# A change to a kernel

A Trainium2 kernel in Tile. Each change is traced through the code before it is run; then its result is given, and at the end why.

## The inputs

From the reference program:

~~~python
D_MODEL = 1024
BATCH = 1
SEQ = 256
DEPTH = 2
GRID_W = 64
CTX_LEN = 256
HEAD_DIM = 64
ROPE_BASE = 10000.0
EPS = 1e-6
NEG_INF = -1e30
ATTN_SCALE = HEAD_DIM ** -0.5
Q_BLOCK = 128
CHUNK = 128
A_GROUPS = 4
A_GROUP_DIM = 128
A_WIDTH = A_GROUPS * A_GROUP_DIM
B_HEADS = 4
B_QK_WIDTH = 2 * B_HEADS * HEAD_DIM
B_V_DIM = 2 * HEAD_DIM
B_V_WIDTH = B_HEADS * B_V_DIM
KV_START = 2 * A_WIDTH + B_QK_WIDTH
EVEN_IN = 2 * A_WIDTH + 2 * B_QK_WIDTH + B_V_WIDTH
EVEN_OUT = A_WIDTH + B_V_WIDTH
C_HEADS = 16
C_KV_HEADS = 4
C_GROUP = C_HEADS // C_KV_HEADS
WINDOW = 128
C_Q_WIDTH = C_HEADS * HEAD_DIM
C_KV_WIDTH = C_KV_HEADS * HEAD_DIM
C_IN = C_Q_WIDTH + 2 * C_KV_WIDTH
FFN_HIDDEN = ((8 * D_MODEL + 3 * 256 - 1) // (3 * 256)) * 256
N_EVEN = (DEPTH + 1) // 2
N_ODD = DEPTH // 2
CHUNK_2 = 64
SWA_HEADS = 8
SWA_KV_HEADS = 2
SWA_GROUP = SWA_HEADS // SWA_KV_HEADS
SWA_WINDOW = 128
SWA_WIN_CHUNKS = (SWA_WINDOW + CHUNK_2 - 1) // CHUNK_2
RWKV_HEADS = 4
RWKV_W_RANK = 64
def setup_inputs(seed=0):
    out = dict(first_inputs(seed))
    for name, value in second_inputs(seed + 1).items():
        if name != "x":
            out[name + "_2"] = value
    return out
def setup_inputs(seed=0):
    import zlib
    import numpy as np
    out = dict(_drawn_inputs(seed))
    spreads = {}
    factors = {'norm1_g': 4.962,
     'norm2_g': 4.889,
     'sgu_b': 2.839,
     'diff_lq1': 8.0,
     'diff_lk1': 2.965,
     'diff_lq2': 2.913,
     'diff_subln_g': 6.918,
     'odd_sink': 8.0,
     'swa_sinks_2': 8.0,
     'rwkv_w_up_2': 4.546,
     'rwkv_a0_2': 8.0,
     'rwkv_k_k_2': 6.424,
     'rwkv_k_a_2': 4.824,
     'rwkv_gn_g_2': 5.117,
     'rwkv_gn_b_2': 8.0,
     'gate_bias_2': 4.828,
     'router_b_2': 5.618}
    for name, (base, spread) in spreads.items():
        noise = np.random.default_rng([zlib.crc32(name.encode()), seed]).standard_normal(out[name].shape)
        drawn = base * np.exp(spread * noise) if base else spread * noise
        out[name] = __import__('jax').numpy.asarray(drawn.astype(out[name].dtype))
    for name, factor in factors.items():
        out[name] = (out[name] * factor).astype(out[name].dtype)
    return out
~~~

## The kernel

This version passes the check below. Parts that the changes do not touch are left out, as marked.

~~~python
import math
from contextlib import ExitStack
import numpy as np
import concourse.bass as bass
import concourse.tile as tile
from concourse import mybir
from concourse._compat import with_exitstack
F32 = mybir.dt.float32
F32R = mybir.dt.float32r
BF16 = mybir.dt.bfloat16
I32 = mybir.dt.int32
AF = mybir.ActivationFunctionType
OP = mybir.AluOpType
AX = mybir.AxisListType
PSUM = bass.MemoryType.PSUM
P = 128
D = 1024
KD = 8
NEG = -1e30
PRI = 300
def host_constants():
# ... lines 22 to 46 left out
    c["iota"] = np.broadcast_to(k + 1, (P, P)) * 1.0
# ... lines 48 to 53 left out
    for name, a in c.items():
        a = np.ascontiguousarray(a, dtype=np.float32)
        off[name] = (n, a.shape[1])
        cols.append(a)
        n += a.shape[1]
# ... lines 59 to 69 left out
class Net:
    def __init__(self, ctx, tc, a, out, dump=None):
# ... lines 72 to 77 left out
        self.pm = ctx.enter_context(tc.tile_pool(name="mi", bufs=4, space=PSUM))
# ... lines 79 to 89 left out
        self.x = self.cp.tile([P, 2, D], F32, name="xstate")
# ... lines 91 to 113 left out
        t = pool.tile([P, n], F32, name=name, tag=tag or name, **({"bufs": bufs} if bufs else {}))
# ... lines 115 to 118 left out
    def mi(self):
        return self.pm.tile([P, 512], F32, name="mi", tag="mi")
    @staticmethod
# ... lines 122 to 163 left out
    def extend(self, *rings):
        self.more_rings, self.turns = list(rings), {}
    def ring(self, tag, shape, dt):
        own = 3 if tag == "raw" else 4
        rings = [(self.wp, own)] + [(pool, more[tag]) for pool, more in self.more_rings if tag in more]
        i = self.turns[tag] = self.turns.get(tag, -1) + 1
        i %= sum(n for _, n in rings)
        for pool, n in rings:
            if i < n:
                return pool.tile(shape, dt, name=tag, tag=tag, bufs=n)
            i -= n
    def prefetch(self, w, c0, cw, n=1):
        for key, args in self.plan(w, c0, cw)[:n]:
            self.ahead.append((key, self.wload(*args)))
    def wload(self, src, n, cw, f0):
# ... lines 179 to 189 stand in the diff
            self.nlo += 1
            e = nc.gpsimd if self.lo_pool and self.nlo % self.lo_pool == 0 else nc.vector
            e.tensor_tensor(out=lo, in0=s, in1=hi.bitcast(F32), op=OP.subtract)
            a = f0 + c
# ... lines 194 to 210 stand in the diff
                    v = view[:, j:j + m, c0:c0 + cw]
                    out.append((repr(v), (v, m * cw, cw, (k + j) * cw)))
            k += nk
        return out
    def pieces(self, w, c0, cw, pre=None):
        behind = []
        for i, (key, args) in enumerate(self.plan(w, c0, cw)):
            if pre and i == 2:
                behind = [self.made]
            if self.ahead:
                was, parts = self.ahead.pop(0)
                assert was == key, (was, key)
            else:
                with ExitStack() as es:
                    for ins in [*behind, self.behind] if i < 3 else ():
                        if ins is not None:
                            es.enter_context(self.tc.issue_after(ins.ins))
                    parts = self.wload(*args)
            if i == 0 and pre:
                with self.tc.high_priority(offset=PRI):
                    behind = [pre()]
                behind.append(self.closed)
                self.made, self.closed = behind[0], None
            yield parts
    @staticmethod
    def cut(cw):
        n = -(-cw // 512)
        step = 512 if cw > 1024 else -(-cw // n)
        step += step % 2
        return [(b, min(step, cw - b)) for b in range(0, cw, step)]
    def gemm_tok(self, lhs, w, c0, cw, toks, evac, tail=1, head=1, pre=None, nxt=None):
        nc = self.nc
        K = sum(v.shape[1] for v in w)
        banks = self.cut(cw)
        ps = {(t, b): self.acc() for t in toks for b, _ in banks}
        held, done = {t: [] for t in toks}, dict.fromkeys(toks, 0)
        n = len(self.plan(w, c0, cw))
        todo = pre and list(toks[1:])
        for i, parts in enumerate(self.pieces(w, c0, cw, pre is not None and (lambda: pre(toks[0])))):
            upto = i if i == n - 1 else -1 if i < min(head, n) - 1 else min(i, n - tail - 1)
            if i == n - 1 and nxt is not None:
                self.prefetch(*nxt)
            for t in toks:
                held[t].append(parts)
                m = i + 1 if t == toks[0] else upto + 1
                mine, done[t] = sum(held[t][done[t]:m], []), max(m, done[t])
                if not mine:
                    continue
                left = len(mine) * len(banks)
                for b, bw in banks:
                    for k, ca, cb, hi, lo in mine:
                        if todo and upto >= 0 and left == len(mine) * len(banks) // 2:
                            with self.tc.high_priority(offset=PRI):
                                self.made = pre(todo.pop(0))
                        left -= 1
                        c, m = max(b, ca), min(b + bw, cb) - max(b, ca)
                        if m <= 0:
                            continue
                        xh, xl = lhs(k, t)
                        o = ps[t, b][:, c - b:c - b + m]
                        nc.tensor.matmul(o, xh, hi(c, m), start=k == 0, stop=False)
                        nc.tensor.matmul(o, xh, lo(c, m), start=False, stop=False)
                        nc.tensor.matmul(o, xl, hi(c, m), start=False, stop=k == K - 1 and c + m == b + bw)
                    if i == n - 1:
                        with self.tc.high_priority(offset=PRI):
                            evac(t, b, bw, ps[t, b][:, :bw])
                if upto < 0 and todo:
                    with self.tc.high_priority(offset=PRI):
                        self.made = pre(todo.pop(0))
                self.step(self.bgn * sum(cb - ca for _, ca, cb, *_ in mine) / 2048 / len(toks))
    def gemm_feat(self, rhs, w, c0, cw, evac, pre=None):
        nc = self.nc
        K = sum(v.shape[1] for v in w)
# ... lines 284 to 286 left out
        todo = self.plan(w, c0, cw)
        for i, parts in enumerate(self.pieces(w, c0, cw)):
            held += parts
            if pre is not None and i < min(2, len(todo)) - 1:
                continue
            for n0, n1 in ((0, 512),) if pre is None else ((0, 256), (256, 512)):
                if pre is not None:
                    with self.tc.high_priority(offset=PRI):
                        pre(n0 // 256)
                for b in range(nb):
# ... lines 297 to 303 left out
                    if i == len(todo) - 1 and n1 == 512:
                        evac(b, ps[b])
            held, pre = [], None
            self.step(self.bgn)
    def split(self, hi, lo, src, eng=None):
        if eng is None:
            self.nc.scalar.copy(hi, src)
        else:
            eng.tensor_copy(hi, src)
        return self.nc.vector.tensor_tensor(out=lo, in0=src, in1=hi.bitcast(F32), op=OP.subtract)
# ... lines 314 to 318 left out
    def to_feat(self, z, K, hi, lo, affine=None, turned=None):
        nc = self.nc
        for k0 in range(0, K, 4):
# ... lines 322 to 324 left out
            if affine is not None:
                xt = self.sp.tile([P, 512], F32, name="xt", tag="xt", bufs=3)
                v = xt[:, :m * P].rearrange("p (k n) -> p k n", k=m)
                for j in range(m):
                    sc, sh = affine(k0 + j)
                    if k0 % 8:
                        nc.scalar.activation(v[:, j], src[:, j], AF.Identity, scale=sc, bias=0.0 if sh is None else sh)
                    elif sh is None:
# ... lines 333 to 336 left out
            last = self.split(hi[:, k0:k0 + m], lo[:, k0:k0 + m], src, nc.vector if affine is not None and k0 % 8 == 0 else None)
        return last
    def rms_sum(self, ss, src, h, junk):
        sl = slice(h * 512, h * 512 + 512)
        self.nc.scalar.activation(junk, src[:, sl], AF.Square, accum_out=ss[:, h:h + 1])
    def rms_end(self, ss, src, out, eps=1e-6):
        nc = self.nc
        v = self.sp.tile([P, 3], F32, name="rv", tag="rv")
        nc.vector.tensor_scalar(out=v[:, 0:1], in0=ss[:, 0:1], scalar1=ss[:, 1:2], scalar2=D * eps, op0=OP.add, op1=OP.add)
        nc.vector.tensor_scalar(out=v[:, 1:3], in0=self.quart[:, 1:3], scalar1=v[:, 0:1], scalar2=None, op0=OP.mult)
        return nc.vector.tensor_scalar(out=out, in0=src, scalar1=self.rsqrt1(v), scalar2=math.sqrt(D), op0=OP.mult, op1=OP.mult)
# ... lines 348 to 353 left out
    def close_rms(self, hs, gate, z):
        ss = {}
        def ev(t, b, bw, ps, c0=0):
            b += c0
            self.residual(hs[t], slice(b, b + bw), ps, gate(t))
# ... lines 359 to 410 left out
    def ada(self, l, s, norm=None):
# ... lines 412 to 415 left out
        for h in range(2):
            ps = self.mi()
            for g in range(2):
                raw = self.ring("raw", [P, 2048], F32)
                v = raw.rearrange("p (k n) -> p k n", k=4)
                i = nc.sync.dma_start(v, w[:, 4 * g:4 * g + 4, s * D + h * 512:s * D + h * 512 + 512])
# ... lines 422 to 431 left out
            nc.scalar.copy(mod, ps)
            pf = self.mi()
            rw = slice(64 * h, 64 * h + 64)
# ... lines 435 to 438 left out
            if norm is not None:
# ... lines 440 to 443 left out
    def later(self, *gens, front=False):
        self.bg = [*gens, *self.bg] if front else [*self.bg, *gens]
        return gens[-1]
    def step(self, n=1):
# ... lines 448 to 454 left out
    def finish(self, upto=None):
        while self.bg and (upto is None or any(g is upto for g in self.bg)):
            self.step()
    def gate_rows(self, l, s, c, out):
# ... lines 459 to 461 left out
        nc.gpsimd.dma_start(out, d.rearrange("(o p) k -> o (p k)", o=1).broadcast_to([P, D]))
# ... lines 463 to 476 left out
    def residual(self, h, sl, ps, g):
        nc = self.nc
        nc.vector.tensor_tensor(out=ps, in0=ps, in1=g[:, sl], op=OP.mult)
        nc.vector.tensor_tensor(out=h[:, sl], in0=h[:, sl], in1=ps, op=OP.add)
    def modulated(self, zs, sc, sh, xh, xl):
        def pre(t, turned=None):
            c, sl = t // 2, slice(t * P, t * P + P)
            return self.to_feat(zs[t], KD, xh[:, :, sl], xl[:, :, sl], lambda k: (sc[:, k, c:c + 1], sh[:, k, c:c + 1]), turned)
# ... lines 485 to 488 left out
    def z4(self, name):
        return self.zp.tile([P, D], F32, name=name, tag="s4", bufs=4)
    def block1_layer0(self, ctxs):
# ... lines 492 to 494 left out
        with ExitStack() as es:
            pool = es.enter_context(tc.tile_pool(name="l0", reuse_waits="tile", bufs=1))
            self.t2n = 2
            s8 = lambda shape, name, dt=F32: pool.tile(shape, dt, name=name, tag="s8", bufs=6)
# ... lines 499 to 501 left out
            self.later(self.ada(0, 0), self.ada(0, 1, "norm1_g"))
            self.step(4)
            self.in_turn(hs[0], xin[:P, :])
            self.step(2)
# ... lines 506 to 512 left out
            def pre(t):
# ... lines 514 to 518 left out
                if t < 3:
                    zs.append(self.rms_z(hs[t + 1], self.z4("z")))
# ... lines 521 to 523 left out
            def proj(c0, name, **kw):
                o = s8([P, 4, 512], name)
                def ev(t, b, bw, ps):
                    if t % 2:
                        nc.scalar.copy(o[:, t, :], ps)
                    else:
                        nc.vector.tensor_copy(o[:, t, :], ps)
                self.gemm_tok(lhs, w, c0, 512, toks, ev, **kw)
# ... lines 532 to 546 left out
            self.later(self.ada(0, 2), self.ada(0, 3), self.ada(0, 4, "norm2_g"), self.ada(0, 5))
# ... lines 548 to 551 left out
            self.later(heads_T(q, qT), front=True)
# ... lines 553 to 555 left out
            self.later(heads_T(kk, kT), front=True)
# ... lines 557 to 563 left out
            def scores(t, h):
                kb0, nkb = (0, 4) if t < 2 else (2, 2)
                nk = nkb * P
# ... lines 567 to 570 left out
                ss = [self.mi()[:, :nk] for i in range(2)]
                for i in range(2):
                    r = slice(64 * i, 64 * i + 64)
                    nc.tensor.matmul(ss[i], qT[r, h, t * P:(t + 1) * P], kT[r, h, kb0 * P:kb0 * P + nk],
# ... lines 575 to 578 left out
                for i in range(2):
                    nc.scalar.activation(pr[:, i, :nk], ss[i], AF.Exp, bias=mx[:, i:i + 1], scale=0.125,
# ... lines 581 to 584 left out
                nc.vector.scalar_tensor_tensor(out=pr[:, 0, :nk], in0=pr[:, 1, :nk], scalar=r1, in1=pr[:, 0, :nk],
                                               op0=OP.mult, op1=OP.add)
                nc.vector.reciprocal(z[:, 0:1], z[:, 0:1])
            def turn(t, h):
                kb0, nkb = (0, 4) if t < 2 else (2, 2)
                nk = nkb * P
# ... lines 591 to 595 left out
                nc.scalar.copy(aT[:, :nk], pt[:, :nk])
                state[t, h] = aT, z
            def values(t, h):
# ... lines 599 to 617 left out
                on.append(o)
            self.later(self.staged([((lambda t=t, h=h: scores(t, h)), (lambda: None), (lambda t=t, h=h: turn(t, h)),
# ... lines 620 to 629 left out
            def sgu_norm():
# ... lines 631 to 645 left out
                for t in toks:
# ... lines 647 to 652 left out
                    pg = self.mi()
                    for g in range(4):
                        nc.tensor.matmul(pg[:, g * P:(g + 1) * P], sgw[:, g, :], v[:, t, g * P:(g + 1) * P], start=True, stop=True)
                    nc.vector.tensor_tensor(out=v[:, t].rearrange("p (g n) -> p g n", g=4),
                                            in0=pg.rearrange("p (g n) -> p g n", g=4),
                                            in1=sgb.unsqueeze(2).to_broadcast([P, 4, P]), op=OP.add)
                    yield
            self.later(sgu_norm())
# ... lines 661 to 663 left out
            gbt = s8([P, 2, D], "gbt")
# ... lines 665 to 667 left out
            for t in toks:
                sl = slice(t * P, t * P + P)
# ... lines 670 to 676 left out
            for t in toks:
                sl = slice(t * P, t * P + P)
# ... lines 679 to 691 left out
        with tc.tile_pool(name="f0", reuse_waits="tile", bufs=1) as pool:
# ... lines 693 to 728 left out
    def swiglu_tok(self, lhs_in, w_g, w_u, w_o, ncol, pool, evac, toks=(0, 1), pre=None, nxt=None):
# ... lines 730 to 735 left out
        for c0, cw in chunks:
# ... lines 737 to 744 left out
            for t in toks:
                sl = (slice(None), slice(c0 // P, c0 // P + kc), slice(t * P, t * P + P))
# ... lines 747 to 749 left out
        self.gemm_tok(lhs, [w_o(c0, cw) for c0, cw in chunks], 0, D, toks, evac, tail=3, nxt=nxt)
    def block1_layer1(self, ctxs):
        nc, a, tc = self.nc, self.a, self.tc
        hs = [self.x[:, 0], self.x[:, 1]]
        with tc.tile_pool(name="l1", reuse_waits="tile", bufs=1) as pool:
# ... lines 755 to 815 left out
    def block1_ffn1(self):
        nc, a, tc = self.nc, self.a, self.tc
        hs = [self.x[:, 0], self.x[:, 1]]
        with tc.tile_pool(name="f1", reuse_waits="tile", bufs=1) as pool:
# ... lines 820 to 825 left out
            xp = self.xparts()
            self.mix_consts()
            self.load_vec(0)
            self.swiglu_tok(
# ... lines 830 to 834 left out
                nxt=(self.w_in(0), 768, 1024))
            self.extend()
    def attend(self, H, nk, q, k, v, masks, nsink, o, pool, ps_s, ps_t, extra=None):
# ... lines 838 to 890 left out
        def values(g, hs, last):
# ... lines 892 to 910 left out
            for h0 in range(0, H, 8):
                n = min(8, H - h0)
                sl = slice(h0 * 64, (h0 + n) * 64)
# ... lines 914 to 926 left out
        per = 4
# ... lines 928 to 944 left out
    def swa(self, L, p, pool):
# ... lines 946 to 949 left out
        for i in range(2):
            qT.append(pool.tile([P, 2, 256], F32, name="qTs", tag="qT", bufs=4))
# ... lines 952 to 999 left out
    def dsa(self, L, p, pool):
# ... lines 1001 to 1020 left out
        for t in range(2):
            nk = (t + 1) * P
# ... lines 1023 to 1039 left out
            nc.vector.tensor_tensor(out=sc[:, t * P:nk], in0=sc[:, t * P:nk], in1=self.mchunk, op=OP.add)
            for n in range(8):
                m8 = pool.tile([P, 8], F32, name="m8", tag="m8", bufs=2)
                nc.vector.max(out=m8, in_=sc[:, :nk])
                nc.vector.match_replace(out=sc[:, :nk], in_to_replace=m8, in_values=sc[:, :nk], imm_value=-2e30)
# ... lines 1045 to 1047 left out
            nc.vector.tensor_scalar(out=sm[:, :nk], in0=sc[:, :nk], scalar1=-2e30, scalar2=NEG, op0=OP.not_equal,
                                    op1=OP.mult)
            items += self.attend(4, nk, lambda h, t=t: qT[row(h), h // 2, t * P:(t + 1) * P],
                                 lambda h, nk=nk: [kT[row(h), 0, :nk]], lambda h, j: p[:, j, 320:384], [(0, sm[:, :nk])], None,
                                 p[:, t, 0:256], pool, self.mi, self.mi)
        yield from self.staged(items)
    def rwkv(self, L, pr, pool, rpool):
# ... lines 1055 to 1072 left out
        for c, eng in ((slice(768, 1024), nc.vector), (slice(0, 768), nc.gpsimd)):
# ... lines 1074 to 1078 left out
            if eng is nc.vector:
# ... lines 1080 to 1089 left out
        pw, pa_, pg = self.mi(), self.mi(), self.mi()
        for t in range(2):
            c = slice(t * 256, t * 256 + 256)
            x = slice(t * P, t * P + P)
            nc.tensor.matmul(pw[:, c], loT[0:64, x], ups[0:64, 0:256], start=True, stop=True)
            nc.tensor.matmul(pa_[:, c], loT[64:128, x], ups[64:128, 0:256], start=True, stop=True)
            nc.tensor.matmul(pg[:, c], loT[:, 256 + t * P:256 + t * P + P], ups[:, 256:512], start=True, stop=True)
# ... lines 1097 to 1103 left out
        nc.scalar.copy(gv, pg)
# ... lines 1105 to 1161 left out
        half = lambda i: slice(64 * i, 64 * i + 64)
# ... lines 1163 to 1178 left out
        def prod(lhsT, rhs, evac, n=64):
# ... lines 1180 to 1187 left out
            for t in range(2):
                evac(t, ps[t][:, :4 * n].rearrange("p (m n) -> p m n", m=4))
        prod(lambda m, rw: LK[rw, m, 0, :], lambda m, rw: v[rw, m // 4, (m % 4) * 64:(m % 4) * 64 + 64],
             lambda t, ps: nc.scalar.copy(AZ[:, t, 1, :].rearrange("p (h n) -> p h n", h=4), ps))
# ... lines 1192 to 1200 left out
        for s in (2, 4, 8, 16, 32):
            CT, M1 = mt("CT"), mt("M1")
            nc.gpsimd.tensor_tensor(out=CT, in0=LabT, in1=m8(self.offT[s]), op=OP.mult)
            prod(lambda m, rw: CT[rw, m], lambda m, rw: T[rw, m], lambda t, ps: nc.scalar.copy(M1[:, 4 * t:4 * t + 4], ps))
# ... lines 1205 to 1214 left out
        prod(lambda m, rw: TT[rw, m], lambda m, rw: AZ[rw, m // 4, :, (m % 4) * 64:(m % 4) * 64 + 64],
             lambda t, ps: nc.scalar.copy(GH[:, t], ps), n=P)
# ... lines 1217 to 1219 left out
        for t in range(2):
            for h in range(4):
                for cl in range(2):
                    rw, ow = half(cl), half(h % 2)
                    cc = ((h // 2) * 2 + t) * 64
                    hc = slice(t * 256 + h * 64, t * 256 + h * 64 + 64)
# ... lines 1226 to 1265 left out
        py, px = self.mi(), self.mi()
# ... lines 1267 to 1284 left out
        nc.scalar.copy(y, py)
# ... lines 1286 to 1315 left out
    def block2_mixer(self, L, xp, norm, after):
        nc, a, tc = self.nc, self.a, self.tc
        lhs = lambda k, t: (xp[t][0][:, k], xp[t][1][:, k])
        w = self.w_in(L)
        with ExitStack() as es:
            pool = es.enter_context(tc.tile_pool(name=f"m{L}", reuse_waits="tile", bufs=1))
            self.r4, self.r2, self.aTn = 10, 9, 2
            r4 = lambda shape, name, dt=F32: pool.tile(shape, dt, name=name, tag="r4", bufs=self.r4)
            early = es.enter_context(ExitStack())
            rpool = early.enter_context(tc.tile_pool(name=f"rwkv{L}", reuse_waits="tile", side="right", bufs=1))
            def proj(c0, cw, name, tag, bufs, pool=pool, **kw):
                o = pool.tile([P, 2, cw], F32, name=name, tag=tag, bufs=bufs)
                def ev(t, b, bw, ps):
                    if t:
                        nc.scalar.copy(o[:, t, b:b + bw], ps)
                    else:
                        nc.vector.tensor_copy(o[:, t, b:b + bw], ps)
                self.gemm_tok(lhs, w, c0, cw, range(2), ev, **kw)
                return o
            gates = {}
            def gate(i):
                gt = [r4([P, D], "gate") for _ in range(2)]
                gb = self.bcast(a["gate_bias_2"][L, i], pool, f"gb{L}{i}", D, tag="r4", bufs=self.r4)
# ... lines 1339 to 1342 left out
                self.gemm_tok(lhs, w, 3272 + i * D, D, range(2), ev)
# ... lines 1344 to 1346 left out
            def branch(i, o):
                r0, wd = rows[i]
                nk = wd // P
                oh, ol = ([r4([P, nk, P], n, F32R) for _ in range(2)] for n in ("oh", "ol"))
                for t in range(2):
                    self.to_feat(o(t), nk, oh[t], ol[t])
                first = not mg
                if first:
                    mg.extend(r4([P, D], "mg") for _ in range(2))
# ... lines 1356 to 1363 left out
                self.gemm_tok(lambda k, t: (oh[t][:, k], ol[t][:, k]),
                              [a["w_branch_2"][L][r0:r0 + wd, :].rearrange("(p k) n -> p k n", p=P)], 0, D, range(2), ev)
            pr = proj(768, 1024, "p_rwkv", "p_rwkv", 1, rpool, head=2, pre=norm(pool, xp, tag="r4", bufs=self.r4), nxt=(w, 0, 768))
            g_rwkv = self.later(self.rwkv(L, pr, pool, rpool))
            self.bgn = 3
            psw = proj(0, 768, "p_swa", "pp", 3)
            g_swa = self.later(self.swa(L, psw, pool))
# ... lines 1371 to 1373 left out
            g_fox = self.later(self.fox(L, pfx, pool))
            self.later(self.rest)
            pds = proj(2564, 708, "p_dsa", "pp", 3)
            g_dsa = self.later(self.dsa(L, pds, pool))
# ... lines 1378 to 1380 left out
            late = after.enter_context(tc.tile_pool(name=f"late{L}", reuse_waits="tile", side="right", bufs=1))
            self.late = late, dict(raw=1, whi=2, wlo=2)
            self.extend(self.late)
# ... lines 1384 to 1400 left out
            self.gemm_tok(lambda k, t: (mp[t][0][:, k], mp[t][1][:, k]),
                          [a["w_out_2"][L].rearrange("(p k) n -> p k n", k=KD)], 0, D, range(2), self.close(),
                          head=2, tail=3, pre=prem)
    def close(self):
# ... lines 1405 to 1407 left out
        def ev(t, b, bw, ps):
# ... lines 1409 to 1411 left out
            if b + bw < D:
# ... lines 1413 to 1417 left out
    def gain(self, L, which, pool, xp, tag="lnb", bufs=2, now=False):
        nc, a = self.nc, self.a
        g, b = a["ln_g_2"][L, which], a["ln_b_2"][L, which]
        gb, bb = (self.bcast(v, pool, f"lnb{L}{which}{i}", D, tag=tag, bufs=bufs) for i, v in enumerate((g, b)))
# ... lines 1422 to 1428 left out
        def pre(t):
            z = self.x[:, t]
            last = self.to_feat(z, KD, xp[t][0], xp[t][1], lambda k: (gf[:, k:k + 1], bf[:, k:k + 1]))
# ... lines 1432 to 1437 left out
    @staticmethod
# ... lines 1439 to 1442 left out
    def mix_consts(self):
        c = self.xp
# ... lines 1445 to 1449 left out
    def load_vec(self, L):
        n = sum(w for _, w in VECS)
        t = self.bcast(self.a["vecs"][L], self.xp, f"vec{L}", n, tag="vec", bufs=1)
# ... lines 1453 to 1456 left out
    def xparts(self):
        return [tuple(self.xp.tile([P, KD, P], F32R, name=n, tag="xp", bufs=4) for n in ("xh", "xl")) for _ in range(2)]
    def block2_layer0(self):
        nc, a, tc = self.nc, self.a, self.tc
        xp = self.xparts()
        fg = self.feat(a["final_g"], self.cp, "final_g")
        def final(pool, xp, tag, bufs):
            gb = self.bcast(a["final_g"], pool, "fgb", D, tag=tag, bufs=bufs)
            def pre(t):
                z = self.x[:, t]
                return self.to_feat(z, KD, xp[t][0], xp[t][1], lambda k: (fg[:, k:k + 1], None))
            self.rest = self.put_off(lambda t: nc.gpsimd.tensor_tensor(out=self.x[:, t], in0=self.x[:, t], in1=gb, op=OP.mult))
            return pre
        with ExitStack() as es:
            self.block2_mixer(0, xp, final, es)
            pool = es.enter_context(tc.tile_pool(name="f2", reuse_waits="tile", bufs=1))
            xp = self.xparts()
            pre = self.gain(0, 0, pool, xp)
            self.later(iter(range(6)), self.rest)
            lhs = lambda k, t: (xp[t][0][:, k], xp[t][1][:, k])
            w1, w3 = (a[n][0].rearrange("(p k) n -> p k n", k=KD) for n in ("ffn_w1_2", "ffn_w3_2"))
            self.swiglu_tok(lhs, lambda c0, cw: w1[:, :, c0:c0 + cw], lambda c0, cw: w3[:, :, c0:c0 + cw],
                            lambda c0, cw: a["ffn_w2_2"][0][c0:c0 + cw, :].rearrange("(p k) n -> p k n", p=P), 2816, pool,
                            self.close(), pre=pre, nxt=(self.w_in(1), 768, 1024))
            self.extend()
        self.x2parts = self.xparts()
        self.load_vec(1)
    def moe_loads(self, pool):
        nc, a, E = self.nc, self.a, 8
        rw = pool.tile([P, KD, E], F32, name="rw")
        nc.gpsimd.dma_start(rw, a["router_w_2"][0].rearrange("(p k) n -> p k n", k=KD))
        rb = pool.tile([2 * E, 1], F32, name="rb")
        nc.vector.memset(rb, 0.0)
        nc.gpsimd.dma_start(rb[:E], a["router_b_2"][0].rearrange("(e o) -> e o", o=1))
        tri, iota = (self.const(n, pool) for n in ("tri", "iota"))
        rhl = pool.tile([P, KD, 2, E], F32R, name="rhl")
        self.split(rhl[:, :, 0], rhl[:, :, 1], rw, nc.vector)
        return tri, iota, rhl, rb
    def moe(self, xp, pre, loads, pool):
        nc, a, tc = self.nc, self.a, self.tc
        alpha = (2 * 2) ** 0.25
# ... lines 1498 to 1504 stand in the diff
        ones = one.to_broadcast([P, P])
        fold = pool.tile([2 * E, E], F32, name="fold")
        nc.vector.tensor_tensor(out=fold, in0=self.ident[:2 * E, :E], in1=self.ident[:2 * E, E:2 * E], op=OP.add)
        top2 = pool.tile([P, 2, E], F32, name="top2")
        nc.vector.memset(top2, 3e38)
        lt = self.sp.tile([P, 512], F32, name="lt", tag="xt", bufs=3)
        lg = self.mi()[:, :2 * E].rearrange("p (t e) -> p t e", t=2)
        last, evac = [], []
        for t in range(2):
            with tc.high_priority(offset=PRI):
                last.append(pre(t))
            pl = self.mi()[:2 * E, :P]
            for k in range(KD):
                for i, x in enumerate(xp[t]):
                    nc.tensor.matmul(pl, rhl[:, k].rearrange("p i e -> p (i e)"), x[:, k], start=k == 0 and i == 0,
                                     stop=k == KD - 1 and i == 1)
            l = lt[:2 * E, t * P:t * P + P]
            evac.append(nc.scalar.activation(l, pl, AF.Identity, bias=rb))
            nc.tensor.matmul(lg[:, t], l, fold, start=True, stop=True)
        top = pool.tile([P, 2, E], F32, name="top")
        sel = pool.tile([P, 2, E], F32, name="sel")
        for t in range(2):
            nc.vector.max(out=top[:, t], in_=lg[:, t])
        nc.vector.tensor_copy(top2[:, :, 0:2], top[:, :, 0:2])
        for t in range(2):
            nc.vector.match_replace(out=sel[:, t], in_to_replace=top2[:, t], in_values=lg[:, t], imm_value=-3e38)
        nc.vector.tensor_scalar(out=sel, in0=sel, scalar1=-3e38, scalar2=None, op0=OP.is_equal)
        prk = self.mi()
        nc.tensor.matmul(prk[:, 0:E], tri, sel[:, 0], start=True, stop=True)
        nc.tensor.matmul(prk[:, E:2 * E], ones, sel[:, 0], start=True, stop=False)
        nc.tensor.matmul(prk[:, E:2 * E], tri, sel[:, 1], start=False, stop=True)
        rk = pool.tile([P, 2, E], F32, name="rk")
        ranked = nc.vector.scalar_tensor_tensor(out=rk, in0=prk[:, :2 * E].rearrange("p (t e) -> p t e", t=2), scalar=1.0, in1=sel,
# ... lines 1538 to 1547 stand in the diff
        ci = pool.tile([1, 1], I32, name="cmaxi")
        def weights():
            nv1 = pool.tile([P, 2], F32, name="nv1")
            nc.vector.tensor_scalar(out=nv1, in0=top[:, :, 0], scalar1=-1.0, scalar2=None, op0=OP.mult)
            e2 = pool.tile([P, 2], F32, name="e2")
            for t in range(2):
                nc.scalar.activation(cmb[:, t], lg[:, t], AF.Exp, bias=nv1[:, t:t + 1])
                nc.scalar.activation(e2[:, t:t + 1], top[:, t, 1:2], AF.Exp, bias=nv1[:, t:t + 1])
            nc.vector.tensor_scalar(out=e2, in0=e2, scalar1=1.0, scalar2=None, op0=OP.add)
            nc.vector.reciprocal(e2, e2)
            nc.vector.tensor_tensor(out=cmb, in0=cmb, in1=sel, op=OP.mult)
            nc.vector.tensor_tensor(out=cmb, in0=cmb, in1=e2.unsqueeze(2).to_broadcast([P, 2, E]), op=OP.mult)
            pn = self.mi()
            for t in range(2):
                nc.tensor.matmul(pn[:, :E], ones, sel[:, t], start=t == 0, stop=t == 1)
            nc.vector.reduce_max(out=cm, in_=pn[0:1, :E], axis=AX.X)
            nc.vector.tensor_copy(ci, cm)
        def experts(base):
            rkb = rk
            if base:
                rkb = pool.tile([P, 2, E], F32, name="rkb")
                nc.vector.tensor_scalar(out=rkb, in0=rk, scalar1=-float(base), scalar2=None, op0=OP.add)
# ... lines 1570 to 1596 stand in the diff
                cw = self.sp.tile([P, 1], F32, name="cw", tag="cw")
                nc.vector.tensor_copy(cw, pc[:, e:e + 1])
                yield
                pt = self.mi()
                for t in range(2):
                    nc.tensor.transpose(pt[:, t * P:(t + 1) * P], Gf(t), self.ident)
                GT = pool.tile([P, 256], F32R, name="GT", tag="GT", bufs=2)
                nc.scalar.copy(GT, pt[:, :256])
                st["w", e] = cw, GT
                yield
            def turn(e):
                gs = st.pop(("g", e))
                hh, hl = st["h", e] = [pool.tile([P, 11, P], F32R, name=n, tag=n) for n in ("hh", "hl")]
                for k0 in range(0, 11, 4):
# ... lines 1611 to 1614 left out
                    self.split(hh[:, k0:k0 + m], hl[:, k0:k0 + m], pt[:, :m * P].rearrange("p (k n) -> p k n", k=m))
                    yield
            def scatter1(e, t, sl):
                GT, (yh, yl) = st["w", e][1], st["y", e]
                po = self.mi()
                nc.tensor.matmul(po, GT[:, t * P:(t + 1) * P], yh[:, sl], start=True, stop=False)
                nc.tensor.matmul(po, GT[:, t * P:(t + 1) * P], yl[:, sl], start=False, stop=True)
                nc.vector.scalar_tensor_tensor(out=self.x[:, t, sl], in0=self.x[:, t, sl],
                                               scalar=1.0 if base or e else alpha, in1=po, op0=OP.mult, op1=OP.add)
            def scatter(e):
                for t in range(2):
                    for h in range(2):
# ... lines 1627 to 1635 stand in the diff
                yh, yl = st["y", e] = [self.xp.tile([P, D], F32R, name=n, tag="xp", bufs=4) for n in ("yh", "yl")]
                def ev(t, b, bw, ps):
                    sl = slice(b, b + bw)
                    nc.scalar.activation(yh[:, sl], ps, AF.Copy, scale=cw)
                    nc.vector.scalar_tensor_tensor(out=yl[:, sl], in0=ps, scalar=cw, in1=yh[:, sl].bitcast(F32),
                                                   op0=OP.mult, op1=OP.subtract)
                    if e == E - 1:
                        for t in range(2):
                            scatter1(e, t, sl)
                            nc.vector.bn_stats(out=stats[t][:, b // 512], in_=self.x[:, t, sl])
                self.gemm_tok(lambda k, t: (hh[:, k], hl[:, k]), w2[e], 0, D, (0,), ev, nxt=nxt, tail=3 if e == E - 1 else 1)
            def finish():
                rows = self.ring("raw", [P, 2048], F32)
                gb, bb = rows[:, :D], rows[:, D:]
                for d, n in ((gb, "ln_g_2"), (bb, "ln_b_2")):
                    self.in_turn(d, a[n][1, 1].rearrange("(o n) -> o n", o=1).broadcast_to([P, D]))
                os = [pool.tile([P, H], F32, name="out", tag="gs", bufs=2) for _ in range(2)]
                with tc.high_priority(offset=PRI):
# ... lines 1654 to 1662 left out
                    for t, h in ((1, 1), (0, 0), (0, 1), (1, 0)):
                        mean, r = mv[:, t, 0:1], rs[:, 2 * t:2 * t + 1]
                        sl = slice(h * 512, h * 512 + 512)
                        x, g, b, d = self.x[:, t, sl], gb[:, sl], bb[:, sl], os[t][:, sl]
# ... lines 1667 to 1669 left out
                            nc.gpsimd.tensor_tensor(out=d, in0=d, in1=b, op=OP.add)
                        else:
                            with tc.issue_after(last.ins):
                                nc.vector.scalar_tensor_tensor(out=d, in0=x, scalar=mean, in1=g, op0=OP.subtract, op1=OP.mult)
                                last = nc.vector.scalar_tensor_tensor(out=d, in0=d, scalar=r, in1=b, op0=OP.mult, op1=OP.add)
                        (nc.scalar if h else nc.sync).dma_start(out[t * P:(t + 1) * P, sl], d)
            self.bgn = 1
            for e in range(E + 1):
                if e < E:
                    if e == 0:
                        for _ in gather(0):
# ... lines 1681 to 1688 stand in the diff
                    self.behind = None
                self.finish()
                if e:
                    down(e - 1, (w3[e], 0, H) if e < E else None)
                    if e < E:
                        self.later(scatter(e - 1))
                if e < E:
                    self.later(weigh(e))
                    up(e, w3, lambda t, b, bw, ps: nc.vector.tensor_tensor(out=gs[:, b:b + bw], in0=ps, in1=gs[:, b:b + bw],
                                                                           op=OP.mult),
                       (w1[e + 1], 0, H) if e + 1 < E else (w2[e], 0, D))
                    self.finish()
                    self.later(turn(e))
# ... lines 1702 to 1704 left out
        _, (most,) = nc.values_load_multi_w_load_instructions(ci[0:1, 0:1], min_val=0, max_val=256)
        with tc.If(most > P):
            experts(P)
        self.lo_pool = 0
    def block2_layer1(self):
        nc, a, tc = self.nc, self.a, self.tc
        with ExitStack() as es:
            self.block2_mixer(1, self.x2parts, lambda *v, **kw: self.gain(0, 1, *v, **kw), es)
            pool = es.enter_context(tc.tile_pool(name="moe", reuse_waits="tile", bufs=1))
            xp = self.xparts()
            loads = self.moe_loads(pool)
            self.moe(xp, self.gain(1, 0, pool, xp, tag="gs", now=True), loads, pool)
# ... lines 1717 to 1729 left out
    def block1(self, stop):
        tc = self.tc
        with tc.tile_pool(name="ctxst", reuse_waits="tile", bufs=1) as cxp:
            self.b1 = cxp
            ctxs = cxp.tile([P, 2, D], F32, name="ctxs")
            self.ada_setup()
            with tc.tile_pool(name="zx", reuse_waits="tile", side="right", bufs=1) as self.zp:
# ... lines 1737 to 1741 left out
            self.xp = self.ctx.enter_context(tc.tile_pool(name="xparts", reuse_waits="tile", side="right", bufs=1))
# ... lines 1743 to 1745 left out
def kernel_body(ctx: ExitStack, tc: tile.TileContext, ins: dict, out: bass.AP):
    Net(ctx, tc, ins, out).run()
_OUTS = [((1, 256, 1024), "float32")]
def kernel(**inputs):
# ... lines 1750 to 1754 left out
    for name, v in layout(inputs).items():
        arrays[f"in_{name}_dram"] = v
        ins[name] = nc.dram_tensor(f"in_{name}_dram", v.shape, mybir.dt.from_np(v.dtype), kind="ExternalInput").ap()
    outs = [nc.dram_tensor(f"out_{i}_dram", shape, mybir.dt.from_np(np.dtype(dtype)), kind="ExternalOutput").ap()
            for i, (shape, dtype) in enumerate(_OUTS)]
# ... lines 1760 to 1763 left out
~~~

## The check

Each version is built for the chip and then run in the instruction-level simulator with its race detector on. The run must end, and the outputs must be finite and agree with the reference within bounds. A version can fail by a data race, a semaphore race, a deadlock, NaN or inf, wrong values, a read of memory that it has not written, or a refusal by the build. The simulator fills memory that was never written with NaN and refuses most reads of bytes that still belong to an earlier tile. Tile gives a tile its slot at its first write; tiles of one tag take their slots in the order in which the code first writes them, while other ready work may be reordered; a deadlock over slots is found when the kernel is built. The race detector takes semaphore waits and drains, with what follows from them, as order. Queue order serves between TensorE's matmuls and transposes, except in the row-tile case below; on another engine it does not order a compute instruction's write after an earlier compute instruction's read, whatever the distance. It also counts as data races, when nothing orders them, two engines on one PSUM bank and 32-partition quadrant, reads included; two matmuls from different row tiles of one tiling mode into one bank and quadrant; and two Pool instructions in which different Q7 cores both read or both write the same 16 partitions, the cores being counted from each operand's start partition. A wait on an engine's compute instruction covers its earlier compute instructions. Most reads of SBUF or PSUM bytes last written under another tensor's name are refused, padding included.

## Change 1, to the kernel above

~~~diff
--- before.py
+++ after.py
@@ -179,11 +179,11 @@
         nc = self.nc
         raw = self.ring("raw", [P, 2048], F32)
         nc.sync.dma_start(raw[:, :n] if len(src.shape) == 2 else raw[:, :n].rearrange("p (k n) -> p k n", n=cw), src)
-        step = 1024 if len(src.shape) == 2 else 1024 // cw * cw
-        out = []
-        for c in range(0, n, step):
-            m = min(step, n - c)
-            s = raw[:, c:c + m]
+        step = 1024 // cw * cw
+        out, c = [], 0
+        for end in self.ends(n, cw, 1024, f0) if len(src.shape) == 2 else [min(i + step, n) for i in range(0, n, step)]:
+            m = end - c
+            s = raw[:, c:end]
             hi = self.ring("whi", [P, m], F32R)
             lo = self.ring("wlo", [P, m], F32R)
             nc.scalar.copy(hi, s)
@@ -194,17 +194,30 @@
             for k in range(a // cw, -(-(a + m) // cw)):
                 o = k * cw - a
                 out.append((k, max(0, -o), min(cw, m - o), *((lambda c, n, d=d, o=o: d[:, o + c:o + c + n]) for d in (hi, lo))))
+            c = end
         return out
-    @staticmethod
-    def plan(w, c0, cw):
+    @classmethod
+    def ends(cls, n, cw, most, f0=0):
+        edges = [r + b + w for r in range(0, f0 + n, cw) for b, w in cls.cut(cw)]
+        edges = [e - f0 for e in edges if f0 < e <= f0 + n]
+        out, at = [], 0
+        for e, after in zip(edges, edges[1:] + [None]):
+            if after is None or after - at > most:
+                out.append(e)
+                at = e
+        return out
+    @classmethod
+    def plan(cls, w, c0, cw):
         k, out = 0, []
         for view in w:
             nk = view.shape[1]
             if cw > 1024:
                 flat = view.rearrange("p k n -> p (k n)")
-                for f in range(0, nk * cw, 2048):
-                    v = flat[:, f:min(f + 2048, nk * cw)]
+                f = 0
+                for e in cls.ends(nk * cw, cw, 2048):
+                    v = flat[:, f:e]
                     out.append((repr(v), (v, v.shape[1], cw, k * cw + f)))
+                    f = e
             else:
                 for j in range(0, nk, 2048 // cw):
                     m = min(2048 // cw, nk - j)
@@ -1498,7 +1511,7 @@
         out = self.dump["x2_1"] if self.out is None else self.out.rearrange("o s d -> (o s) d")
         E, H = 8, 1408
         self.lo_pool = 6
-        self.extend(self.late, (pool, dict(raw=1)))
+        self.extend(self.late, (pool, dict(raw=3)))
         tri, iota, rhl, rb = loads
         one = pool.tile([P, 1], F32, name="one")
         nc.vector.memset(one, 1.0)
@@ -1538,10 +1551,10 @@
                                        op0=OP.add, op1=OP.mult)
         last[0] = last[1]
         last[1] = ranked
-        xth, xtl = (pool.tile([P, 2, D], F32R, name=n) for n in ("xth", "xtl"))
+        xth, xtl = (pool.tile([P, 2, KD, P], F32R, name=n) for n in ("xth", "xtl"))
         for t in range(2):
             with tc.issue_after(last[t].ins), tc.issue_after(evac[t].ins):
-                self.split(xth[:, t], xtl[:, t], self.x[:, t])
+                self.split(xth[:, t], xtl[:, t], self.x[:, t].rearrange("p (q k) -> p k q", k=KD))
         self.behind = last[1]
         cmb = pool.tile([P, 2, E], F32, name="cmb")
         cm = pool.tile([1, 1], F32, name="cmax")
@@ -1570,27 +1583,24 @@
             w1, w3 = ([[a[n][0, e].rearrange("(p k) n -> p k n", k=KD)] for e in range(E)] for n in ("exp_w1_2", "exp_w3_2"))
             w2 = [[a["exp_w2_2"][0, e].rearrange("(p k) n -> p k n", p=P)] for e in range(E)]
             G, gx, st = {}, {}, {}
-            def gather(g):
-                G[g] = self.xp.tile([P, 2, 2, P], F32R, name="G", tag="xp", bufs=4)
+            def gather(e):
+                G[e] = self.xp.tile([P, 2, P], F32R, name="G", tag="xp", bufs=4)
                 for t in range(2):
-                    for e in range(2):
-                        nc.vector.tensor_scalar(out=G[g][:, t, e], in0=iota, scalar1=rkb[:, t, 2 * g + e:2 * g + e + 1],
-                                                scalar2=None, op0=OP.is_equal)
-                gh, gl = gx[g] = [pool.tile([P, KD, 256], F32R, name=n, tag=n, bufs=2) for n in ("gh", "gl")]
-                for k in range(0, KD, 2):
+                    nc.vector.tensor_scalar(out=G[e][:, t], in0=iota, scalar1=rkb[:, t, e:e + 1], scalar2=None, op0=OP.is_equal)
+                gh, gl = gx[e] = [pool.tile([P, KD, P], F32R, name=n, tag=n, bufs=2) for n in ("gh", "gl")]
+                for k in range(0, KD, 4):
                     for i, (x, d) in enumerate(((xth, gh), (xtl, gl))):
-                        pg = self.mi().rearrange("p (k n) -> p k n", k=2)
-                        for j in range(2):
+                        pg = self.mi().rearrange("p (k n) -> p k n", k=4)
+                        for j in range(4):
                             for t in range(2):
-                                nc.tensor.matmul(pg[:, j], x[:, t, k + j::KD], G[g][:, t].rearrange("p e s -> p (e s)"),
-                                                 start=t == 0, stop=t == 1)
+                                nc.tensor.matmul(pg[:, j], x[:, t, k + j], G[e][:, t], start=t == 0, stop=t == 1)
                         if i:
-                            nc.vector.tensor_copy(d[:, k:k + 2], pg)
+                            nc.vector.tensor_copy(d[:, k:k + 4], pg)
                         else:
-                            nc.scalar.copy(d[:, k:k + 2], pg)
+                            nc.scalar.copy(d[:, k:k + 4], pg)
                     yield
             def weigh(e):
-                Gf = lambda t: G[e // 2][:, t, e % 2].bitcast(F32)
+                Gf = lambda t: G[e][:, t].bitcast(F32)
                 pc = self.mi()
                 for t in range(2):
                     nc.tensor.matmul(pc[:, 0:E], Gf(t), cmb[:, t], start=t == 0, stop=t == 1)
@@ -1627,9 +1637,8 @@
                         scatter1(e, t, slice(h * 512, h * 512 + 512))
                         yield
             def up(e, w, evac, nxt):
-                gh, gl = gx[e // 2]
-                sl = slice(e % 2 * P, e % 2 * P + P)
-                self.gemm_tok(lambda k, t: (gh[:, k, sl], gl[:, k, sl]), w[e], 0, H, (0,), evac, nxt=nxt)
+                gh, gl = gx[e]
+                self.gemm_tok(lambda k, t: (gh[:, k], gl[:, k]), w[e], 0, H, (0,), evac, nxt=nxt)
             def down(e, nxt):
                 hh, hl = st.pop(("h", e))
                 cw = st["w", e][0]
@@ -1681,8 +1690,8 @@
                             pass
                         if not base:
                             weights()
-                    if e % 2 == 0 and e + 2 < E:
-                        self.later(gather(e // 2 + 1))
+                    if e + 1 < E:
+                        self.later(gather(e + 1))
                     gs = st["g", e] = pool.tile([P, H], F32, name="gs", tag="gs", bufs=2)
                     up(e, w1, lambda t, b, bw, ps: nc.scalar.activation(gs[:, b:b + bw], ps, AF.Silu),
                        (w2[e - 1], 0, D) if e else (w3[e], 0, H))
~~~

### Trace

1. The diff, hunk by hunk.
- `wload`: two-dimensional sources are cut at `ends(n, cw, 1024, f0)`, three-dimensional ones at multiples of `step`. Touches tags `whi`, `wlo` and offset `c`.
- `ends`/`plan`: DMA pieces with `cw > 1024` end on bank edges; touches tag `raw`.
- `extend`: `raw` in the moe pool goes from 1 to 3.
- `xth`, `xtl`: `[P, 2, D]` becomes `[P, 2, KD, P]`, filled through a rearranged `self.x`.
- `gather`: one expert per call. `G` is `[P, 2, P]` on tag `xp`, `gh`/`gl` are `[P, KD, P]`, and each `mi` bank holds 4 k-slices.
- `weigh`, `up`: indexed by `e`.
- Main loop: `gather(e + 1)` on every trip with `e + 1 < E`.

2. Pieces for `cw = 1408`. `cut` gives (0,512), (512,512), (1024,384). Edges are 512, 1024, 1408, 1920, 2432, 2816, 3328, 3840, 4224, 4736, 5248, 5632. With limit 2048, 1920 is taken because 2432 exceeds it. Next comes 3840, since 4224 − 1920 = 2304, then 5632, since 6144 − 3840 = 2304. The pattern repeats after four rows, so 8 rows give six pieces and the last ends at 11264. Lengths 1920, 1920 and 1792 fit `raw[:, :n]`.

3. Chunks inside a piece.
- Piece 0, f0 = 0: edges 512, 1024, 1408, 1920; ends 1024 and 1920; chunks 1024 and 896.
- Piece 1, f0 = 1920: relative edges 512, 896, 1408, 1920; ends 896 and 1920; chunks 896 and 1024.
- Piece 2, f0 = 3840: relative edges 384, 896, 1408, 1792; chunks 896 and 896.
- Last piece, f0 = 9472: same pattern as piece 2, ending at 1792.
No chunk exceeds 1024, the largest `whi`/`wlo` size in the passing code. `c = end` sits after the inner loop, and the lambda's `c` is a parameter, so `a = f0 + c` is right on the next trip.

4. Could `step = 1024 // cw * cw` be 0 and break `range(0, n, step)`? For 1408 it is 0, but that list is only the `else` arm. `plan` makes two-dimensional views only in the `cw > 1024` arm, and those take `ends`. Three-dimensional views have `cw <= 1024`, so `step` is positive.

5. Does the new cutting disturb the accumulation flags? Piece 0 yields k=0 columns 0..1024, then k=0 columns 1024..1408, then k=1 columns 0..512. Bank 0 gets k=0 over 512 columns with `start=k == 0`, then k=1. Bank 2 gets k=0 over 384 columns in one part. The Trainium skill's PSUM page says that a `first_mm` matmul clears the bits of its whole bank. That would hurt only if a k=0 bank were split, and every chunk end is a bank edge, so each bank gets one `start`. Stop falls at k=7 with `c + m == b + bw`. Rows reach each bank in ascending k.

6. Prefetch keys: `prefetch` and `pieces` both call `self.plan`, so `assert was == key` compares views built by one function. `w2` has cw = 1024 and keeps six pieces of at most two rows.

7. Weight rings: `raw` has 3 + 1 + 3 = 7 slots. `whi` and `wlo` have 4 + 2. `toks` is `(0,)` for the experts, so `m = i + 1` consumes each piece at once, and two chunks per piece never hold six slots. `ring` passes `bufs=n`, the pool's own count, so `raw` in the moe pool is always declared with 3.

8. Space: two more `raw` buffers cost 2 × 2048 × 4 = 16384 bytes per partition. `gh` and `gl` shrink from 8192 to 4096 bytes with two buffers each, which gives back 4 × 4096 = 16384. `xth`/`xtl` stay at 8192 bytes each. `G` shares the 4096-byte `xp` slots. Net growth of the moe pool is 0, so the sum stays where it was.

9. `xth` contents. `rearrange("p (q k) -> p k q", k=KD)` maps (k, q) to column 8q + k. The old read `x[:, t, k + j::KD]` took columns k + j, k + j + 8, and so on: the same set in the same order. Shapes in `split` agree, `[P, 8, 128]` on each side. ScalarE and VectorE read a stride of 8 fp32 elements in SBUF, which costs speed only; VectorE's faster modes are not needed. Weight rows come as `(p k) n`, feature 8p + k, matching output partition q.

10. Gather in PSUM. `self.mi()` is 512 fp32, viewed as `[P, 4, 128]`, one bank. For each j the matmuls are t=0 with start and t=1 with stop. Does j=1's start damage j=0? It clears bits, not data, and j=0's pair is already complete; no later matmul adds to j=0. Trips k=0 and k=4 fill `d[:, 0:4]` and `d[:, 4:8]`, all eight slices. The copy reads all four written parts, `[P, 4, 128]` on both sides.

11. Selectors: `rkb[:, t, e:e + 1]` is the per-partition scalar for expert e, and `G[e][:, t]` is `[P, 128]` in F32R. `Gf(t)` bitcasts that same tile, and `pt` receives two 128-column transposes. `up` takes `gh[:, k]`, 128 slots. Each is written in full under its own name before its read.

12. Can tag `xp`, with four slots, now deadlock, as `G` lasts per expert? Code order of first writes: G0; G1 during `up(0, w1)`; G2 during `up(1, w1)`; y0h, y0l in `down(0)`; G3 during `up(2, w1)`; y1h, y1l. `weigh(0)` ran in `up(0, w3)` or the `self.finish()` behind it, so G0 is free by `down(0)`. Live then: G1, G2, y0h, y0l, four. `scatter(0)` and `weigh(1)` end by the finish after `up(1, w3)`, freeing three before G3. At `down(1)`: G2, G3, y1h, y1l. The middle trips repeat. At e = 7 there is no gather; `down(6)` has G7 and two y tiles. At e = 8 only y7 is added. The first four `xp` tiles from `xparts` have their last printed reads in the router matmuls, before G0. Each allocation waits only on earlier code.

13. `gh`/`gl`, two buffers: gh2 is written during `up(1, w1)` and needs gh0's slot. The last read of gh0 is `up(0, w3)`, earlier in code. gh[e+1] exists before `up(e+1, w1)`, since `self.finish()` after `up(e, w1)` drains the generator. Queue order turn(e−1), gather(e+1) adds no dependence through `hh`/`hl`, as they are freed by `down(e−2)`.

14. `experts(P)` under `tc.If`: fresh `G`, `gx`, `st`; `xth`/`xtl` are not overwritten by `scatter1`, which writes `self.x`. `gather(0)` reads `rkb`, written just before. Lines 1702 to 1704 are left out and not guessed at.

15. Weighing. The riskiest access is the `xp` slot reuse by y0l, at exactly four live tiles; it is closed by the `self.finish()` after `up(e, w3)`, which drains `weigh(e)`. Next comes the whole-bank clearing at k=0, closed by chunk ends lying on `cut` edges. Space nets to zero. No fault was found, and the forecast is that the version passes.

Verdict before the run: it passes the check (chance of passing: 90 in 100).

### Result

The version passed the check. It also gave the right result on a Trainium2 chip.

## Why change 1 passed

A near version was refused by the build:

~~~text
ValueError: Not enough space for pool "moe" with 85.34375 kb per partition, max_allocated=0 in MemoryType.SB. There was 82.4375 kb per partition left
  Pool allocated at kernel.py:1722
  line 1770, in kernel: kernel_body(tc, ins, outs[0])
~~~

From that version to this one:

~~~diff
--- before.py
+++ after.py
@@ -1585,5 +1585,5 @@
             G, gx, st = {}, {}, {}
             def gather(e):
-                G[e] = pool.tile([P, 2, P], F32R, name="G", tag="G", bufs=3)
+                G[e] = self.xp.tile([P, 2, P], F32R, name="G", tag="xp", bufs=4)
                 for t in range(2):
                     nc.vector.tensor_scalar(out=G[e][:, t], in0=iota, scalar1=rkb[:, t, e:e + 1], scalar2=None, op0=OP.is_equal)
~~~

The tightest place is the SBUF space of pool "moe". `self.extend(self.late, (pool, dict(raw=3)))` adds two `raw` buffers, 2 × 8192 = 16384 bytes per partition. `gh` and `gl` as `[P, KD, P]` with `bufs=2` give back 4 × 4096 = 16384, so the printed changes cancel.

The near version differs only in `pool.tile([P, 2, P], F32R, name="G", tag="G", bufs=3)`: 3 × 1024 = 3072 bytes, 3 kb. Its message asks for 85.34375 kb with 82.4375 left. Without those 3 kb the pool needs 82.34375, which fits by 0.09375 kb, 96 bytes.

`G[e] = self.xp.tile([P, 2, P], F32R, name="G", tag="xp", bufs=4)` puts `G` in 4096-byte slots that the `xp` tag already holds. The price is slot sharing. At `down(0)` G1, G2, y0h and y0l fill all four slots; y0l needs G0's. `weigh(0)`, G0's last reader, is drained by the `self.finish()` after `up(0, w3)`, so the slot comes free.

The rule, that a pool must fit the space left, comes from the message; the sizes come from the code.

The trace in hindsight. The forecast was right. Step 8 decided the space: +16384 and −16384 recount to 0, with `G` inside 4096-byte `xp` slots. It formed no total, so it could not show that only 96 bytes remain; the near version's message supplies that. Step 12 closed the slot order, and its four live tiles at `down(0)` and `down(1)` recount. Steps 2, 3 and 5 recount too: pieces 1920, 1920, 1792, chunks of at most 1024, every chunk end a `cut` edge. The result settles the doubts over space, over a slot deadlock and over the cleared bank at k=0. Step 14 left lines 1702 to 1704 open without resting on them; whether a run entered `experts(P)` is not shown.

To carry over. When a change adds ring buffers to a nearly full pool and splits a tile into one per expert, sum the pool's bytes against what is left. If the new tile borrows another tag's slots, count the live tiles at each first write and, where all the slots are taken, find what ends the last read of one of their holders earlier in the code.
